# A change to a kernel

A Trainium2 kernel in raw Bass. Each change is traced through the code before it is run; then its result is given, and at the end why.

## The inputs

From the reference program:

~~~python
D_MODEL = 2048
BATCH = 1
SEQ = 512
DEPTH = 1
DEC_BATCH = 1
DEC_SEQ = 32
PAST_LEN = 512
CHUNK = 64
RMS_EPS = 1e-6
GDN_HEADS = 8
GDN_HEAD_DIM = 128
GDN_WIDTH = GDN_HEADS * GDN_HEAD_DIM
GDN_CONV = 4
GDN_CONV_DIM = 3 * GDN_WIDTH
DIFF_HEADS = 8
DIFF_HEAD_DIM = 64
DIFF_V_DIM = 2 * DIFF_HEAD_DIM
DIFF_QK_WIDTH = DIFF_HEADS * 2 * DIFF_HEAD_DIM
DIFF_WIDTH = DIFF_HEADS * DIFF_V_DIM
ATTN_BLOCK = 128
MEM_TOKENS = 256
MEM_HEADS = 4
MEM_HEAD_DIM = D_MODEL // MEM_HEADS
PEER_HEADS = 8
PEER_N_KEYS = 128
PEER_EXPERTS = PEER_N_KEYS * PEER_N_KEYS
PEER_TOPK = 16
PEER_QUERY_DIM = 256
PEER_HALF = PEER_QUERY_DIM // 2
PEER_BLOCK = 128
IN_SIZES = (GDN_CONV_DIM, GDN_WIDTH, GDN_HEADS, GDN_HEADS, DIFF_QK_WIDTH, DIFF_QK_WIDTH, DIFF_WIDTH, D_MODEL, D_MODEL)
IN_COLS = sum(IN_SIZES)
kernel_name = 'hybrid_stream_gdn_diffattn_peer_step'
~~~

The reference program's inputs, by name, type and shape:

~~~text
x_prompt: float32 [1, 512, 2048]
x_sample: float32 [1, 32, 2048]
cache_diff_k: float32 [1, 1, 512, 8, 128]
cache_diff_v: float32 [1, 1, 512, 8, 128]
state_gdn: float32 [1, 1, 8, 128, 128]
state_conv: float32 [1, 1, 3, 3072]
cache_mem_k: float32 [1, 1, 256, 4, 512]
cache_mem_v: float32 [1, 1, 256, 4, 512]
mem_prompt: float32 [1, 256, 2048]
norm_mix_g: float32 [1, 2048]
w_in: float32 [1, 2048, 11280]
gdn_conv_w: float32 [1, 4, 3072]
gdn_a_log: float32 [1, 8]
gdn_dt_bias: float32 [1, 8]
gdn_norm_g: float32 [1, 128]
diff_lambda_q1: float32 [1, 64]
diff_lambda_k1: float32 [1, 64]
diff_lambda_q2: float32 [1, 64]
diff_lambda_k2: float32 [1, 64]
diff_subln_g: float32 [1, 128]
w_branch_a: float32 [1, 1024, 2048]
w_branch_b: float32 [1, 1024, 2048]
w_out: float32 [1, 2048, 2048]
norm_cross_g: float32 [1, 2048]
norm_mem_g: float32 [1, 2048]
w_mq: float32 [1, 2048, 2048]
w_mk: float32 [1, 2048, 2048]
w_mv: float32 [1, 2048, 2048]
w_mo: float32 [1, 2048, 2048]
norm_ffn_g: float32 [1, 2048]
peer_w_q: float32 [1, 2048, 2048]
peer_sub_keys: float32 [1, 8, 2, 128, 128]
peer_u: float32 [1, 16384, 2048]
peer_v: float32 [1, 16384, 2048]
final_norm_g: float32 [2048]
~~~

## The kernel

This version passes the check below. Parts that the changes do not touch are left out, as marked.

~~~python
from contextlib import ExitStack
import numpy as np
import concourse.bass as bass
from concourse import mybir
F32 = mybir.dt.float32
F32R = mybir.dt.float32r
U32 = mybir.dt.uint32
ACT = mybir.ActivationFunctionType
ALU = mybir.AluOpType
AX = mybir.AxisListType
P = 128
D = 2048
KD = D // P
NP_, NS = 512, 32
NT = NP_ + NS
HN = NT // 2
MEM = 256
HEADS = 8
DH = 128
CH = 64
HP = HEADS // 2
HALF = (slice(0, CH), slice(CH, 2 * CH))
NCH = NP_ // CH
NPAD = NP_ + CH
LEVELS = 6
MH, MD = 4, 512
EPS = 1e-6
NKEY = 128
TOPK = 16
QT = 5
R = 4
TAIL = 128
ND = NT - TAIL
Q_AT = (0, 128, 256, ND, 384)
Q_TAIL = 3
GT = 32
NGT = ND // GT
QUAD = 4
LAM_INIT = 0.2
T_MV, T_MK, T_GDN, T_FILL = 0, 16, 32, 64
T_MERGE, T_OUT, T_MQ, T_MO, T_PQ = 120, 136, 152, 168, 184
# ... lines 42 to 51 stand in the diff
assert GDN_UNITS * (NCH + 1) + ATT_UNITS * HEADS == N_FILL * F_TILE
N_WEIGHTS = T_PQ + 16
# ... lines 54 to 60 stand in the diff
S_BEFORE = S_OAB + 4 * KD
E_ROWS, E_V, E_END = 32, 16 + 128, 16 + 128 + 128
N_BLOCKS = NKEY // 8
ROW_B, ROW_C = 16, 24
ROW_D = ROW_C + 4 * NGT
CONST = {}
_n = 0
for _name, _w in [("ident", P), ("ones", P), ("upper", CH), ("eye", CH), ("strict", CH), ("nstrict", CH),
                  ("levels", LEVELS * CH), ("iota", P), ("eps", 2), ("slopes", HEADS)]:
    CONST[_name] = (_n, _w)
    _n += _w
N_CONST = _n
SMALL = {}
_n = 0
for _name, _w in [("g_mix", KD), ("g_cross", KD), ("g_mem", KD), ("g_ffn", KD), ("g_final", KD),
                  ("g_gdn", 1), ("g_diff", 1), ("dt_bias", 1), ("a_log", 1), ("lambdas", 4 * 64),
                  ("conv_w", 3 * HEADS * 4), ("conv_state", 3 * HEADS * 3)]:
    SMALL[_name] = (_n, _w)
    _n += _w
N_SMALL = _n
def program(nc, t):
    with ExitStack() as ctx:
        def sem(name):
            return ctx.enter_context(nc.semaphore(name))
        base = -(-nc.sbuf_base // 32) * 32
        ring = ctx.enter_context(nc.sbuf_tensor("ring", [P, R, D], F32))
        H = ctx.enter_context(nc.sbuf_tensor("H", [P, KD, NT], F32))
        BIG = 2 * KD * NT
        OAB_N = HEADS * NPAD + HEADS * NT
        arena = ctx.enter_context(nc.sbuf_tensor("arena", [P, BIG + OAB_N], F32))
        TMP_N = 7744
        tmp = ctx.enter_context(nc.sbuf_tensor("tmp", [P, TMP_N], F32))
        const = ctx.enter_context(nc.sbuf_tensor("const", [P, N_CONST], F32))
        small = ctx.enter_context(nc.sbuf_tensor("small", [P, N_SMALL], F32))
        lamb = ctx.enter_context(nc.sbuf_tensor("lamb", [P, 8], F32))
        psum = ctx.enter_context(nc.psum_tensor("psum", [P, 8, 512], F32))
        def view(buf, start, *shape):
            n = int(np.prod(shape))
            v = buf[:, start:start + n]
            if len(shape) == 2:
                v = v.rearrange("p (a b) -> p a b", a=shape[0])
            if len(shape) == 3:
                v = v.rearrange("p (a b c) -> p a b c", a=shape[0], b=shape[1])
            return v, start + n
        def cst(name, rows=P):
            o, w = CONST[name]
            return const[0:rows, o:o + w]
        def sml(name):
            o, w = SMALL[name]
            return small[:, o:o + w]
        ident, ones, iota = cst("ident"), cst("ones"), cst("iota")
        levels = cst("levels").rearrange("p (l c) -> p l c", l=LEVELS)
        eps = cst("eps")[:, 0:1]
        acc = [psum[:, 2 * b:2 * b + 2, 0:HN] for b in range(2)]
        aux = [psum[:, 4 + 2 * b:6 + 2 * b, 0:HN] for b in range(2)]
        X, _ = view(arena, 0, KD, NT)
        M, _ = view(arena, KD * NT, KD, NT)
        OA, _ = view(arena, BIG, HEADS, NPAD)
        OB, _ = view(arena, BIG + HEADS * NPAD, HEADS, NT)
        OC, _ = view(arena, KD * NT, KD, NT)
        Qc4, _ = view(arena, BIG, KD, NT)
        memT, _ = view(arena, BIG, KD, MEM)
        mem_sq, _ = view(arena, KD * NT, KD, MEM)
        stage = [view(tmp, KD * MEM + 1024 * b, 2, 512)[0] for b in range(2)]
        wba, e = view(tmp, KD * MEM + 2048, KD, 64)
        assert e <= TMP_N - 2 * HN
        w_full = [sem(f"w_full{s}") for s in range(R)]
        tile_done = sem("tile_done")
        acc_free = sem("acc_free")
        consts_in, x_in, mem_in = sem("consts_in"), sem("x_in"), sem("mem_in")
# ... lines 131 to 140 left out
        AT_W = TMP_N - 2 * HN - 2 * D
# ... lines 142 to 255 left out
        assert e <= AT_BG, e
        gU, Dd, ET, ES, A, Bl, QKT, Rt, Tt, XS, EG, kg, qd, sqo, oS, rto = (blk[n] for n in (
            "gU", "Dd", "ET", "ES", "A", "Bl", "QKT", "R", "T", "XS", "EG", "kg", "qd", "sqo", "oS", "rto"))
        names = ("p_bg d_gu p_kt p_vt a_kvt p_kk p_g d_dd a_exp d_a p_x a_x p_rt d_r p_ks d_rr "
                 "p_vn a_vn p_o p_s d_s a_o p_oss a_rto d_o").split()
        s = {n: sem("gdn_" + n) for n in names}
        state_in, qkv_out, chunk_in = sem("state_in"), sem("qkv_out"), [sem("chunk_in0"), sem("chunk_in1")]
        ROWS_OUT = 16 * 3
        bX, bG, bK, bQ = (psum[:, i, :] for i in range(2, 6))
        def hc(ap):
            return ap.rearrange("p (h c) -> p h c", c=CH)
        def bW(n):
            return psum[:, 6 + n, :].rearrange("p (h c) -> p h c", c=DH)
        def left(bank):
            return hc(bank[:, 0:HP * CH])
        def right(bank):
            return hc(bank[:, HP * CH:2 * HP * CH])
        both = psum[:, 3:5, 0:HP * CH]
        def by_half(ap):
            return ap.rearrange("p (s h) c -> p s (h c)", s=2)
        e = 0
        ndist, e = view(flat_H, e, 4, NP_)
        kc, e = view(flat_H, e, 1, NP_)
        early, e = view(flat_H, e, 3, NT)
        assert e <= AT_FILL_HI
        late, e = view(flat_H, AT_FILL_HI, 3, NT)
        ndist_s, e = view(flat_H, e, 1, NT)
        rows = [early, late]
        vc, e = view(flat_H, e, 4, DH)
        sc, e = view(flat_H, e, 2, NT)
        pr, e = view(flat_H, e, 1, NT)
        assert e <= KD * NT
        vt, e = view(tmp, 0, QT, DH)
        aT, e = view(tmp, e, 4, P)
        ob, e = view(tmp, e, 1, NT)
        osq, e = view(tmp, e, 1, NT)
        ort, e = view(tmp, e, 2, HN)
        st, e = view(tmp, e, 1, 16)
        assert e <= AT_W
        kc, pr, ob, osq, st = (v[:, 0, :] for v in (kc, pr, ob, osq, st))
        ndist_s = ndist_s[:, 0, :]
        mx, zz, rz = st[:, 0:2], st[:, 2:4], st[:, 4:6]
        g_diff8 = lamb[:, 5:6]
        lam, nlam = lamb[:, 3:4], lamb[:, 4:5]
        at = {n: sem("att_" + n) for n in
              "dist_in cache_in pvt vt s m e a pT aT o obs oss rt done".split()}
        head_in = [sem("head_in0"), sem("head_in1")]
        fill_full, fill_free, fill_out = sem("fill_full"), sem("fill_free"), [sem(f"fill_out{b}") for b in range(F_SLOTS)]
        lam_step = sem("lam_step")
        AT_RING, AT_H, AT_X = 0, R * D, R * D + KD * NT
        AT_M = AT_X + KD * NT
        AT_OAB = AT_M + KD * NT
        AT_TMP = AT_OAB + OAB_N
        def placed(name, offset, shape, dt=F32R):
            v = nc.alloc_sbuf_tensor_at(name, [P] + list(shape), dt, offset=base + 4 * offset)
            return v[tuple(slice(None) for _ in range(1 + len(shape)))]
        def as_f32(ap):
            return ap.bitcast(F32)
        hm_hi, hm_lo = placed("hm_hi", AT_TMP, [KD, MEM]), placed("hm_lo", AT_OAB, [KD, MEM])
        p_hi, p_lo = placed("p_hi", AT_X, [KD, NT]), placed("p_lo", AT_M, [KD, NT])
        w_first = [placed(f"w_first{b}", AT_OAB + HEADS * NPAD + b * D, [D]) for b in range(2)]
        e_lo = [placed(f"e_lo{b}", AT_RING + b * D, [D]) for b in range(R)]
        w_hi = [placed(f"w_hi{b}", AT_TMP + AT_W + b * D, [D]) for b in range(2)]
        h_lo = placed("h_lo", AT_H, [KD, NT])
        h_hi = placed("h_hi", AT_M, [KD, NT])
        m_hi = placed("m_hi", AT_H, [KD, NT])
        m_lo = placed("m_lo", AT_M, [KD, NT])
        oa_hi, oa_lo = placed("oa_hi", AT_H, [HEADS, NT]), placed("oa_lo", AT_OAB, [HEADS, NPAD])
        ob_hi, ob_lo = placed("ob_hi", AT_H + HEADS * NT, [HEADS, NT]), placed("ob_lo", AT_OAB + HEADS * NPAD, [HEADS, NT])
        sq2 = [view(arena, BIG + b * NT, 2, HN)[0] for b in range(2)]
        sqs, _ = view(arena, BIG + 2 * NT, 2, HN)
        f_hi = [placed(f"f_hi{b}", AT_H + AT_FILL_HI + b * D, [D]) for b in range(2)]
        def hi_of(n):
            return w_first[n % 2] if n < T_FILL else f_hi[n % 2] if n <= T_FILL + F_GDN else w_hi[n % 2]
        w_rounded, w_split, src_rounded, src_split = (sem("w_rounded"), sem("w_split"), sem("src_rounded"),
                                                      sem("src_split"))
        x_tile, sq_tile = sem("x_tile"), sem("sq_tile")
        gate2, e = [], 0
        for b in range(2):
            g2, e = view(tmp, e, 2, NT)
            gate2.append(g2)
        assert e <= AT_W
        gate_in = [sem("gate_in0"), sem("gate_in1")]
        gates_ready, merged = sem("gates_ready"), sem("merged")
        x_moved = sem("x_moved")
        x_done = sem("x_done")
        def hregion(start, a, b):
            return view(H[:, :, :].rearrange("p a b -> p (a b)"), start, a, b)
        k_at = [view(tmp, 0, 8, MEM)[0], hregion(0, 8, MEM)[0]]
        v_at, e = [], 8 * MEM
        for b in range(2):
            v, e = hregion(e, 4, MD)
            v_at.append(v)
        assert 8 * MEM <= AT_W
        pm, e = hregion(e, 4, MEM)
        pms, e = hregion(e, 1, MEM)
        pmT, e = hregion(e, 2, NP_)
        pmTs, e = hregion(e, 2, NS)
        mst, e = hregion(e, 1, 16)
        assert e <= KD * NT
        pms, mst = pms[:, 0, :], mst[:, 0, :]
        ca = {n: sem("cross_" + n) for n in
              "qfree s m e p pT T o oev".split()}
        k_in, K_BEFORE, v_in = head_in, 16 * 3 * (HEADS // 2), [sem(f"v_in{b}") for b in range(2)]
        e_raw = [ring[:, b, :] for b in range(R)]
        e_hi = [placed(f"e_hi{b}", AT_X + b * D, [D]) for b in range(2)]
        def hi_slot(n, reg=None):
            return w_hi[n % 2] if reg is None and n < 2 else e_hi[n % 2]
        Htok = view(arena, 2 * D, 1, D)[0][:, 0, :]
        ytok = Htok
        skT, e = view(arena, 3 * D, 2 * HEADS, NKEY)
        gate_t, e = view(arena, e, 1, P)
        hid_t, e = view(arena, e, 1, P)
        coef_t, e = view(arena, e, 1, P)
        gate_t, hid_t, coef_t = gate_t[:, 0, :], hid_t[:, 0, :], coef_t[:, 0, :]
        assert e <= KD * NT
        qps, e = view(arena, BIG, 2, NT)
        cand, e = view(arena, e, QT, TOPK * TOPK)
        tv, e = view(arena, e, QT, 2 * TOPK)
        tif, e = view(arena, e, QT, 2 * TOPK)
        work, e = view(arena, e, QT, NKEY)
        last, e = view(arena, e, 1, NKEY)
        last = last[:, 0, :]
        cwork, e = view(arena, e, QT, TOPK * TOPK)
        bestv, e = view(arena, e, QT, TOPK)
        abf, e = view(arena, e, 2, QT * TOPK)
        eqb, e = view(arena, e, QT * TOPK, TOPK)
        zs, e = view(arena, e, 1, QT * HEADS)
        best, e = view(arena, e, QT, P)
        slots, e = view(arena, e, 3 * QT, P)
        assert e <= BIG + OAB_N, e
        tv4, tif4 = (v.rearrange("p q (s n) -> p q s n", s=2) for v in (tv, tif))
        abf, slots = abf.rearrange("p a (q n) -> p a q n", q=QT), slots.rearrange("p (j q) n -> p j q n", j=3)
        zs = zs[:, 0, :]
        tiu = ctx.enter_context(nc.sbuf_tensor("tiu", [P, QT, 2 * TOPK], U32))
        selu = ctx.enter_context(nc.sbuf_tensor("selu", [P, 3, QT, TOPK], U32))
        eidx = ctx.enter_context(nc.sbuf_tensor("eidx", [P, P], U32))
        pk = {n: sem("peer_" + n) for n in
              "keys_in qs s sev top gexp sl slT slTe eq g gev gfree hTp hTe idx".split()}
        hid, e = view(tmp, 0, 2, ND)
        slotT, e = view(tmp, e, 3, 4 * P)
        OH = []
        for b in range(2):
            oh, e = view(tmp, e, 8, P)
            OH.append(oh.rearrange("p (j n) a -> p j n a", j=2))
        pick_u = [view(tmp, e, 1, D)[0][:, 0, :], view(arena, 3 * D, 1, D)[0][:, 0, :]]
        assert e + D <= TMP_N
        Gs = [view(arena, BIG + b * P * GT, P, GT)[0] for b in range(2)]
        CQ = QUAD * ND
        c_hi = [placed(f"c_hi{b}", AT_TMP + 2 * ND + 2 * b * CQ, [QUAD, ND]) for b in range(2)]
        c_lo = [placed(f"c_lo{b}", AT_TMP + 2 * ND + (2 * b + 1) * CQ, [QUAD, ND]) for b in range(2)]
        assert 2 * ND + 4 * CQ <= TMP_N
        hidv = [view(arena, BIG + 2 * b * CQ, QUAD, ND)[0] for b in range(2)]
        gatv = [view(arena, BIG + (2 * b + 1) * CQ, NGT, QUAD * GT)[0] for b in range(2)]
        assert 4 * CQ <= OAB_N
        pick_v = [view(arena, KD * NT + b * D, 1, D)[0][:, 0, :] for b in range(4)]
        Y = H[:, :, :]
        dense_rows = [view(arena, 3 * D + b * ND, 1, ND)[0][:, 0, :] for b in range(3)]
        dense_sq = view(arena, 3 * D + 3 * ND, 1, ND)[0][:, 0, :]
        tail_sq, e = view(arena, BIG + 4 * CQ, KD, TAIL)
        assert 4 * ND <= D and e <= BIG + OAB_N
        SQ_DENSE = 1 + 2 * (KD - 2)
        flat_root = root.rearrange("p a b -> p (a b)")
        def last_order(n):
            return (n + KD // 2) % KD
        Z = M
        e_in = [sem(f"e_in{b}") for b in range(R)]
        e_end, h_made = sem("e_end"), sem("h_made")
        q_free, hid_free, hid_ready = sem("q_free"), sem("hid_free"), sem("hid_ready")
        hid_out, g_out = [sem("hid_out0"), sem("hid_out1")], [sem("g_out0"), sem("g_out1")]
        u_picked, v_picked = [sem(f"u_picked{b}") for b in range(2)], [sem(f"v_picked{b}") for b in range(4)]
        dotted, hid_act, tail_sum, tail_T = sem("dotted"), sem("hid_act"), sem("tail_sum"), sem("tail_T")
        hidv_in, gatv_in = [sem(f"hidv_in{b}") for b in range(2)], [sem(f"gatv_in{b}") for b in range(2)]
        c_ready, c_rounded, c_split = sem("c_ready"), sem("c_rounded"), sem("c_split")
        y_full, y_free, y_out = sem("y_full"), sem("y_free"), sem("y_out")
        def tail_slots(r):
            if r < ROW_C:
                return range(0)
            if r < ROW_D:
                return range((r - ROW_C) * 3 // 2, (r - ROW_C + 1) * 3 // 2)
            done = 6 * NGT
            return range(min(TAIL, done + (r - ROW_D) * 6 // 5), min(TAIL, done + (r - ROW_D + 1) * 6 // 5))
        def tail_two(r):
            return [*tail_slots(r), *tail_slots(r + 1)]
        ROW_DOTS = max(r for r in range(NKEY) if len(tail_slots(r)))
        block = ctx.enter_context(nc.Block())
        @block.sync
        def _(sp):
            sp.dma_start(const[:, :], t["consts"]).then_inc(consts_in, 16)
            sp.dma_start(small[:, :], t["small"]).then_inc(consts_in, 16)
            sp.dma_start(memT, t["memT"]).then_inc(mem_in, 16)
            for k in range(R):
                sp.dma_start(ring[:, k, :], t["weights"][k]).then_inc(w_full[k], 16)
            sp.dma_start(X, t["xT"]).then_inc(x_in, 16)
            sp.dma_start(wba, t["w_ba"]).then_inc(ba_in, 16)
            def next_tile(i, k):
                return t["weights"][bass.ds(i * R + k, 1)].rearrange("o p n -> p (o n)")
            with sp.Fori(1, T_FILL // R + 1) as i:
                for k in range(R):
                    sp.wait_ge(tile_done, i * R + (k - R + 1))
                    sp.dma_start(ring[:, k, :], next_tile(i, k)).then_inc(w_full[k], 16)
            def load_chunk(c):
                if c < 2:
                    sp.wait_ge(qkv_out, ROWS_OUT * (HEADS + 1))
                    sp.wait_ge(tile_done, done(T_FILL - 1))
                else:
                    sp.wait_ge(s["d_s"], c - 1)
                sp.dma_start(chunk[c % 2], t["qkv"][:, :, c * CH:(c + 1) * CH].rearrange("r p n -> p r n"))\
                    .then_inc(chunk_in[c % 2], 16)
# ... lines 465 to 472 stand in the diff
            with sp.Fori(T_MERGE // R + 1, N_STREAM // R) as i:
                for k in range(R):
                    sp.wait_ge(tile_done, i * R + (k - R + 1 - N_FILL))
                    sp.dma_start(ring[:, k, :], next_tile(i, k)).then_inc(w_full[k], 16)
            def load(n, src, reg=None, per=0):
                if reg is None and n < R:
                    sp.wait_ge(tile_done, N_STREAM - N_FILL - R + n + 1)
                else:
                    sp.wait_ge(e_end, upto(n - R + 1, reg, per))
                sp.dma_start(e_raw[n % R], src).then_inc(e_in[n % R], 16)
            def queries_and_rows(reg=None):
                for j in range(2):
                    query = t["weights"][T_PQ + j] if reg is None else \
                        t["weights"][bass.ds(reg * 2 + (T_PQ + j), 1)].rearrange("o p n -> p (o n)")
                    row = t["uT"][j] if reg is None else \
                        t["uT"][bass.ds(reg * 2 + j, 1)].rearrange("o p n -> p (o n)")
                    load(2 * j, query, reg, 4)
                    load(2 * j + 1, row, reg, 4)
            queries_and_rows()
            with sp.Fori(1, ROW_B // 2) as i:
                queries_and_rows(i)
            for r in range(ROW_B, NKEY - 8):
                load(r + 16, t["uT"][r])
            for b in range(2):
                sp.wait_ge(g_out[b], 16 * ((NGT + 1 - b) // 2))
            def load_quad(k):
                b = k % 2
                sp.wait_ge(hid_out[1], 16 * (QUAD // 2) * (k + 1))
                sp.wait_ge(hid_out[0], 16 * (QUAD // 2) * (k + 1))
                if k >= 2:
                    sp.wait_ge(c_split, k - 1)
                sp.dma_start(hidv[b], t["hid"][QUAD * k:QUAD * k + QUAD].rearrange("r p n -> p r n"))\
                    .then_inc(hidv_in[b], 16)
                sp.dma_start(gatv[b], t["gates"][:, :, QUAD * k:QUAD * k + QUAD, :].rearrange("t p r n -> p t (r n)"))\
                    .then_inc(gatv_in[b], 16)
            for k in range(2):
                load_quad(k)
            for r in range(NKEY - 8, NKEY):
                load(r + 16, t["uT"][r])
            for B in range(N_BLOCKS):
                for half in range(2):
                    for p in range(4):
                        m = 4 * B + p
                        side = half if B % 2 == 0 else 1 - half
                        cols = slice(side * D // 2, (side + 1) * D // 2)
                        n = E_V + 8 * B + 4 * half + p
                        sp.wait_ge(e_end, n - R + 1)
                        sp.dma_start(e_raw[n % R].rearrange("p (r n) -> p r n", r=2),
                                     t["v"][2 * m:2 * m + 2, :, cols].rearrange("r p n -> p r n"))\
                            .then_inc(e_in[n % R], 16)
                    if B < N_BLOCKS - 1:
                        load_quad(2 * B + 2 + half)
            for c in range(4):
                sp.wait_ge(norm_ready, 8 + c + 1)
                sp.dma_start(t["y"][:, 4 * c:4 * c + 4, :], Z[:, 4 * c:4 * c + 4, :]).then_inc(y_out, 16)
            sp.wait_ge(y_out, 64)
        @block.gpsimd
        def _(pool):
            for g in range(4):
                pool.wait_ge(staged, g + 1)
                pool.dma_start(t["mem_v"][:, :, g * 512:(g + 1) * 512], stage[g % 2]).then_inc(stage_out[g % 2], 16)
            for k in range(KD):
                pool.wait_ge(staged, 4 + k + 1)
                pool.dma_start(t["mem_k"][k], stage[k % 2][:, 0, 0:MEM]).then_inc(stage_out[k % 2], 16)
            pool.wait_ge(tile_done, T_GDN)
            nc.gpsimd.memset(xp[:, :, 0:3], 0.0)
            nc.gpsimd.memset(OA[:, :, NT:NPAD], 0.0)
            pool.drain().then_inc(zeroed, 1)
            pool.wait_ge(ba_full, 1)
            nc.gpsimd.memset(BG, 0.0)
# ... lines 543 to 553 left out
            pool.wait_ge(tile_done, done(T_FILL - 1))
            nc.gpsimd.memset(Sp, 0.0).then_inc(zeroed, 1)
            pool.dma_start(t["conv_state"], conv_out).then_inc(outs, 16)
            pool.wait_ge(s["d_s"], NCH)
# ... lines 558 to 560 left out
            pool.wait_ge(s["d_s"], NCH + 1)
# ... lines 562 to 568 left out
            pool.wait_ge(s["d_o"], NCH + 1)
# ... lines 570 to 575 left out
            pool.wait_ge(fill_full, 2 * (F_GDN + 1))
# ... lines 577 to 649 left out
        def _(pe):
# ... lines 651 to 720 left out
            def fill(u, units):
                for u in range(u, u + units):
                    half, k = u // F_HALF, u % F_HALF
                    tile = T_FILL + u // F_TILE
                    if u % F_TILE == 0:
# ... lines 726 to 737 left out
            def gdn_block(c, u):
# ... lines 739 to 741 left out
                u = fill(u, GDN_FILL["c_qb"])
# ... lines 743 to 748 left out
                u = fill(u, GDN_FILL["c_kv"])
# ... lines 750 to 770 left out
                u = fill(u, GDN_FILL["d_gu"])
                wait_first(s["d_gu"], one)
# ... lines 773 to 780 left out
                u = fill(u, GDN_FILL["d_a"])
                wait_first(s["d_a"], one)
# ... lines 783 to 786 left out
                for lv in range(1, LEVELS):
                    u = fill(u, GDN_FILL["d_r"][lv - 1])
                    wait_first(s["d_r"], c * LEVELS + lv)
# ... lines 790 to 794 left out
                    u = fill(u, GDN_FILL["a_x"])
                    wait_first(s["a_x"], c * (LEVELS - 1) + lv)
# ... lines 797 to 805 left out
                if c == NCH:
# ... lines 807 to 812 left out
                u = fill(u, GDN_FILL["d_rr"])
                wait_first(s["d_rr"], one)
# ... lines 815 to 818 left out
                u = fill(u, GDN_FILL["a_vn"])
                wait_first(s["a_vn"], one)
# ... lines 821 to 836 left out
                u = fill(u, GDN_FILL["a_o"])
                pe.wait_ge(s["a_o"], one)
                nc.tensor.matmul(bQ, ones, sqo, start=True, stop=True).then_inc(s["p_oss"], 1)
                return u
            pe.wait_ge(acc_free, freed(T_FILL + 1))
            u = 0
            for c in range(NCH + 1):
                u = gdn_block(c, u)
            pe.wait_ge(s["d_o"], NCH + 1)
            for h in range(HEADS):
# ... lines 847 to 851 left out
                u = fill(u, ATT_FILL["vt"])
                for q in range(QT):
                    if q == 0:
                        wait_first(at["vt"], h + 1)
                    else:
                        wait_first(at["m"], h * 10 + 2 * q)
                    if q == 4:
                        wait_first(at["cache_in"], h * 32 + 32)
                        wait_first(at["obs"], h * 2 + 1)
# ... lines 861 to 870 left out
                    u = fill(u, ATT_FILL["a"][q])
# ... lines 872 to 881 left out
                    u = fill(u, ATT_FILL["aT"][q])
                    wait_first(at["aT"], h * 5 + q + 1)
                    if q < 4:
                        for b in range(q + 1):
                            mm = nc.tensor.matmul(psum[:, 7, q * P:(q + 1) * P], vt[:, b, :], aT[:, b, :],
                                                  start=(b == 0), stop=(b == q))
                    else:
                        for b in range(4):
                            nc.tensor.matmul(psum[:, 7, 0:NS], vc[:, b, :], aT[:, 0, b * NS:(b + 1) * NS],
                                             start=(b == 0), stop=False)
                        mm = nc.tensor.matmul(psum[:, 7, 0:NS], vt[0:NS, 4, :], aT[0:NS, 1, 0:NS],
                                              start=False, stop=True)
                    mm.then_inc(at["o"], 1)
                u = fill(u, ATT_FILL["obs"])
                wait_first(at["obs"], h * 2 + 2)
# ... lines 897 to 901 left out
            def parts(j, k, hi, lo):
                w = w_hi[j % 2][:, k * P:(k + 1) * P], e_lo[(T_MERGE + j) % R][:, k * P:(k + 1) * P]
# ... lines 904 to 917 left out
            for d in range(KD):
# ... lines 919 to 921 left out
                for dst, hi, lo, k0 in ((acc[d % 2], oa_hi, oa_lo, 0), (aux[d % 2], ob_hi, ob_lo, HEADS)):
                    for k in range(HEADS):
                        if d == 0:
                            pe.wait_ge(src_split, S_OAB + k0 + k + 1)
                        w = w_hi[d % 2][:, (k0 + k) * P:(k0 + k + 1) * P], \
# ... lines 927 to 1070 left out
            def pair_tiles(m0, begins, ends, seg):
                for p in range(4):
# ... lines 1073 to 1077 left out
                    for d in range(8):
                        if first:
                            pe.wait_ge(y_free, 8 * seg + d + 1)
                        for r in range(2):
                            cols = slice((r * 8 + d) * P, (r * 8 + d + 1) * P)
                            w_hi, w_lo = e_hi[n % 2][:, cols], e_lo[n % R][:, cols]
                            for j, (w, c) in enumerate(((w_hi, c_hi), (w_hi, c_lo), (w_lo, c_hi))):
# ... lines 1085 to 1115 left out
        def _(act):
            act.wait_ge(consts_in, 32)
            act.wait_ge(mem_in, 16)
            def round_w(n, reg=None):
                tile = n
                act.wait_ge(w_full[tile % R], upto(16 * (tile // R + 1), reg, 16))
                if 2 <= n < T_FILL + 2:
                    act.wait_ge(tile_done, upto(n - 1, reg, 4))
                elif T_FILL + 2 <= n < T_MERGE + 2:
                    act.wait_ge(fill_full, 2 * (n - 1 - T_FILL))
# ... lines 1126 to 1212 left out
            def serve(u, units):
                for half in range(u // F_HALF, (u + units) // F_HALF):
# ... lines 1215 to 1227 left out
                    if b == 1 and n != F_GDN - 1:
                        round_w(T_FILL + n + 2)
                return u + units
            def gdn_block(c, dyn, u):
                one = c + 1
                u = serve(u, GDN_FILL["c_qb"] + GDN_FILL["c_kv"])
# ... lines 1234 to 1237 left out
                u = serve(u, GDN_FILL["d_gu"])
# ... lines 1239 to 1243 left out
                u = serve(u, GDN_FILL["d_a"])
                for lv in range(1, LEVELS):
                    u = serve(u, GDN_FILL["d_r"][lv - 1])
                    act.wait_ge(s["p_x"], c * LEVELS + (lv + 1))
                    nc.scalar.activation(XS, left(bX), ACT.Copy).then_inc(s["a_x"], 1)
                    u = serve(u, GDN_FILL["a_x"])
                u = serve(u, GDN_FILL["d_rr"])
                act.wait_ge(s["p_vn"], one)
                nc.scalar.activation(VN, bW(1), ACT.Copy).then_inc(s["a_vn"], 1)
                u = serve(u, GDN_FILL["a_vn"])
                act.wait_ge(s["p_o"], one)
                nc.scalar.activation(by_half(sqo), both, ACT.Square).then_inc(s["a_o"], 1)
                nc.scalar.activation(by_half(oS), both, ACT.Copy)
                u = serve(u, GDN_FILL["a_o"])
# ... lines 1258 to 1263 left out
            for c in range(NCH + 1):
                u = gdn_block(c, slice(c * CH, (c + 1) * CH), u)
            act.wait_ge(s["d_o"], NCH + 1)
            act.wait_ge(outs, 48)
            round_w(T_FILL + F_GDN + 1)
            for h in range(HEADS):
                act.wait_ge(at["pvt"], h + 1)
                nc.scalar.activation(vt[:, 0:4, :], psum[:, 6, :].rearrange("p (b n) -> p b n", b=4), ACT.Copy)
                nc.scalar.activation(vt[0:NS, 4, :], psum[0:NS, 7, 0:P], ACT.Copy).then_inc(at["vt"], 1)
                u = serve(u, ATT_FILL["vt"])
                for q in range(QT):
# ... lines 1275 to 1281 left out
                    u = serve(u, ATT_FILL["a"][q])
                    act.wait_ge(at["pT"], h * 5 + q + 1)
                    if q < 4:
                        nc.scalar.activation(aT[:, 0:q + 1, :],
                                             psum[:, 6, 0:w].rearrange("p (b n) -> p b n", n=P),
                                             ACT.Copy).then_inc(at["aT"], 1)
                    else:
                        nc.scalar.activation(aT[0:NS, 1, 0:NS], psum[0:NS, 6, P:P + NS], ACT.Copy)
                        nc.scalar.activation(aT[:, 0, :], psum[:, 6, 0:P], ACT.Copy).then_inc(at["aT"], 1)
                    u = serve(u, ATT_FILL["aT"][q])
                    if q == 3:
                        act.wait_ge(at["o"], h * 5 + 4)
                        act.wait_ge(at["done"], h)
                        nc.scalar.activation(ob[:, 0:NP_], psum[:, 7, :], ACT.Copy).then_inc(at["obs"], 1)
# ... lines 1296 to 1300 left out
                nc.scalar.activation(osq[:, NP_:NT], ob[:, NP_:NT], ACT.Square).then_inc(at["obs"], 1)
                u = serve(u, ATT_FILL["obs"])
# ... lines 1303 to 1478 left out
        def _(dve):
# ... lines 1480 to 1489 left out
            def split_w(n, reg=None):
                slot = n % R
                dve.wait_ge(w_rounded, upto(n + 1, reg, 4))
                nc.vector.tensor_tensor(e_lo[slot], ring[:, slot, :], as_f32(hi_of(n)), ALU.subtract)\
                    .then_inc(w_split, 1)
# ... lines 1495 to 1505 left out
            split_w(0)
            split_w(1)
# ... lines 1508 to 1515 left out
            split_mem(3)
            for n in range(2, T_GDN + 2):
                split_w(n)
                if 3 <= n < 6:
                    mix_add(dve, n - 2)
                if n == 6:
                    mix_last(dve)
                if n == 10:
                    dve.wait_ge(root_ready, 2)
                    nc.vector.reciprocal(root, root)
                    dve.drain()
                if 11 <= n < 15:
                    normed(X, H, sml("g_mix"), root, HN, n - 11)
                if n >= T_MK + 2:
                    k = n - T_MK - 2
                    dve.wait_ge(src_rounded, S_MIX + k + 1)
                    nc.vector.tensor_tensor(p_lo[:, k, :], H[:, k, :], as_f32(p_hi[:, k, :]), ALU.subtract)\
                        .then_inc(src_split, 1)
            dve.wait_ge(lam_step, 2)
            nc.vector.tensor_tensor(lamb[:, 3:4], lamb[:, 2:3], lamb[:, 3:4], ALU.subtract)
            dve.drain()
            nc.vector.tensor_scalar(nlam, lamb[:, 3:4], -1.0, -LAM_INIT, ALU.mult, ALU.add)
            dve.wait_ge(ba_parts, 1)
            gr = BG[32:40, 0:NT]
            nc.vector.tensor_tensor(gr, gr, bgt[32:40, 0:NT], ALU.add)
            dve.drain()
            nc.vector.tensor_scalar(gr, gr, lamb[32:40, 6:7], -1.0, ALU.mult, ALU.mult).then_inc(ba_done, 1)
            cw = sml("conv_w")
            for b in range(2):
                dve.wait_ge(stage_out[b], 16 * 10)
            def first_rows(i, last):
                at_w = T_GDN + (4 * i if last else 0)
                reg = None if last else i
                for j in range(3):
                    n = NP_ + 3 + NS
                    dve.wait_ge(raw_ready, i * 4 + (j + 1))
                    nc.vector.tensor_scalar(yc[:, j, :], xp[:, j, 0:n], cw[:, bass.ds(i * 12 + 4 * j, 1)], None,
                                            ALU.mult)
                    for tap in range(1, 4):
                        dve.drain()
                        nc.vector.scalar_tensor_tensor(
                            out=yc[:, j, :], in0=xp[:, j, tap:tap + n],
                            scalar=cw[:, bass.ds(i * 12 + (4 * j + tap), 1)], in1=yc[:, j, :],
                            op0=ALU.mult, op1=ALU.add)
                    cs = conv_out[:, bass.ds(i, 1), 6 * j:6 * j + 6].rearrange("p o n -> p (o n)")
                    nc.vector.tensor_copy(cs[:, 0:3], xp[:, j, NP_:NP_ + 3])
                    nc.vector.tensor_copy(cs[:, 3:6], xp[:, j, NT + 3:NT + 6])
                    dve.drain().then_inc(conv_done, 1)
                    split_w(at_w + j + 2, reg)
                dve.wait_ge(qk_root, i + 1)
                nc.vector.reciprocal(rqk[:, 0:2, 0:NT], rqk[:, 0:2, 0:NT])
                dve.drain()
                for j in range(2):
                    nc.vector.scalar_tensor_tensor(out=cq[:, j, :], in0=cq[:, j, :],
                                                   scalar=DH ** -0.5 if j == 0 else 1.0,
                                                   in1=rqk[:, j, 0:NT], op0=ALU.mult, op1=ALU.mult)
                dve.drain().then_inc(qk_done, 1)
                split_w(at_w + 5, reg)
            with dve.Fori(0, HEADS - 1) as i:
                first_rows(i, False)
            first_rows(HEADS - 1, True)
            beta3 = bg[:, 0:HP].unsqueeze(2)
            def over_heads(mask):
                return mask.unsqueeze(1).to_broadcast([P, HP, CH])
            def gdn_block(c, dyn):
                one = c + 1
                Qc, Kc = chunk[c % 2][:, 0:HEADS, :], chunk[c % 2][:, HEADS:2 * HEADS, :]
                dve.wait_ge(s["p_bg"], one)
                nc.vector.tensor_copy(bg, bX[:, 0:CH])
                dve.drain()
# ... lines 1586 to 1592 stand in the diff
                nc.vector.tensor_tensor(Dd, right(bX), gcol.unsqueeze(2).to_broadcast([P, HP, CH]), ALU.subtract)
                dve.drain()
                nc.vector.tensor_tensor(ET, Dd, over_heads(cst("upper")), ALU.mult)
                nc.vector.tensor_tensor(ES, Dd, over_heads(cst("nstrict")), ALU.mult)
                dve.drain().then_inc(s["d_dd"], 1)
                dve.wait_ge(s["a_exp"], one)
                dve.wait_ge(s["p_kk"], one)
                nc.vector.tensor_tensor(ES, ES, over_heads(cst("strict")), ALU.mult)
                nc.vector.tensor_tensor(ET, ET, over_heads(cst("upper")), ALU.mult)
                dve.drain()
                nc.vector.tensor_tensor(A, left(bQ), ES, ALU.mult)
                dve.drain()
                nc.vector.tensor_tensor(A, A, beta3.to_broadcast([P, HP, CH]), ALU.mult)
                dve.drain()
                nc.vector.tensor_tensor(Bl, A, over_heads(levels[:, 0, :]), ALU.mult)\
                    .then_inc(s["d_a"], 1)
                nc.vector.tensor_tensor(QKT, right(bQ), ET, ALU.mult)
                dve.wait_ge(s["a_kvt"], c * 2 + 2)
                nc.vector.tensor_tensor(kd, Kt, ek.unsqueeze(2).to_broadcast([P, HP, DH]), ALU.mult)
                nc.vector.tensor_tensor(kg, Kc, EG, ALU.mult)
                nc.vector.tensor_tensor(qd, Qc, EG, ALU.mult)
                idh = over_heads(cst("eye"))
                dve.wait_ge(s["p_x"], c * LEVELS + 1)
                nc.vector.tensor_tensor(Rt, idh, left(bX), ALU.subtract)
                nc.vector.tensor_tensor(Tt, idh, Bl, ALU.subtract)
# ... lines 1618 to 1624 stand in the diff
                    nc.vector.tensor_tensor(Tt, Tt, left(bK), ALU.subtract)
                    if lv + 1 < LEVELS:
# ... lines 1627 to 1639 stand in the diff
                nc.vector.tensor_tensor(Sp, Sp, EG[:, :, CH - 1:CH].to_broadcast([P, HEADS, DH]), ALU.mult)
                dve.drain()
                nc.vector.tensor_tensor(Sp, Sp, psum[:, 6:8, :].rearrange("p s (h c) -> p (s h) c", c=DH), ALU.add)
                dve.drain().then_inc(s["d_s"], 1)
                dve.wait_ge(s["a_rto"], one)
                nc.vector.reciprocal(rto, rto)
                dve.drain()
                nc.vector.tensor_tensor(oS, oS, rto, ALU.mult)
                dve.drain()
                nc.vector.scalar_tensor_tensor(out=OA[:, :, dyn], in0=oS, scalar=sml("g_gdn"), in1=OA[:, :, dyn],
                                               op0=ALU.mult, op1=ALU.mult)
                dve.drain().then_inc(s["d_o"], 1)
            dve.wait_ge(zeroed, 3)
            for c in range(NCH + 1):
                gdn_block(c, slice(c * CH, (c + 1) * CH))
            dve.wait_ge(at["dist_in"], 16)
            slopes = cst("slopes")
            def head_norm(h):
                dst = OB[:, bass.ds(h, 1), :].rearrange("p o (h n) -> p (o h) n", n=HN)
                dve.wait_ge(at["rt"], h + 1)
                nc.vector.reciprocal(ort, ort)
                dve.drain()
                nc.vector.scalar_tensor_tensor(out=dst, in0=ob.rearrange("p (h n) -> p h n", n=HN), scalar=g_diff8,
                                               in1=ort, op0=ALU.mult, op1=ALU.mult).then_inc(at["done"], 1)
            def split_tiles(h, q):
                for k in range(1, N_FILL - F_GDN + 1):
                    if UNITS_AT[QT * h + q] <= F_TILE * k - 12 < UNITS_AT[QT * h + q + 1]:
                        split_w(T_FILL + F_GDN + k)
            def attention_head(h):
                slope = slopes[:, h:h + 1]
                for q in range(QT):
                    w = P * (q + 1) if q < 4 else NT
                    rows = P if q < 4 else NS
                    if h == 0 and q == 4:
                        dve.wait_ge(at["dist_in"], 32)
                    for m in range(2):
                        dve.wait_ge(at["s"], h * 10 + (2 * q + m + 1))
                        if q < 4:
                            nc.vector.scalar_tensor_tensor(
                                out=sc[:, m, 0:w], in0=ndist[:, q, 0:w], scalar=slope, in1=psum[:, 4 + m, 0:w],
                                op0=ALU.mult, op1=ALU.add)
                        else:
                            nc.vector.scalar_tensor_tensor(
                                out=sc[0:NS, m, 0:NP_], in0=ndist_s[0:NS, 0:NP_], scalar=slope[0:NS],
                                in1=psum[0:NS, 4 + m, :], op0=ALU.mult, op1=ALU.add)
                            nc.vector.scalar_tensor_tensor(
                                out=sc[0:NS, m, NP_:NT], in0=ndist_s[0:NS, NP_:NT], scalar=slope[0:NS],
                                in1=psum[0:NS, 7 - m, 64 * m:64 * m + NS], op0=ALU.mult, op1=ALU.add)
                        dve.drain()
                        nc.vector.tensor_reduce(mx[0:rows, m:m + 1], sc[0:rows, m, 0:w], AX.X, ALU.max, negate=True)\
                            .then_inc(at["m"], 1)
                    dve.wait_ge(at["e"], h * 10 + (2 * q + 2))
                    nc.vector.reciprocal(rz[0:rows, :], zz[0:rows, :])
                    dve.drain()
                    nc.vector.tensor_tensor(rz[0:rows, 1:2], rz[0:rows, 1:2], nlam[0:rows], ALU.mult)
                    nc.vector.tensor_scalar(sc[0:rows, 0, 0:w], sc[0:rows, 0, 0:w], rz[0:rows, 0:1], None, ALU.mult)
                    dve.drain()
                    nc.vector.scalar_tensor_tensor(out=pr[0:rows, 0:w], in0=sc[0:rows, 1, 0:w],
                                                   scalar=rz[0:rows, 1:2], in1=sc[0:rows, 0, 0:w],
                                                   op0=ALU.mult, op1=ALU.add).then_inc(at["a"], 1)
                    if q == 0 and h:
                        head_norm(h - 1)
                    split_tiles(h, q)
            for h in range(HEADS):
                attention_head(h)
            head_norm(HEADS - 1)
            split_w(T_MERGE + 1)
            def split_src(lo, src, hi, k, n):
                dve.wait_ge(src_rounded, n + k + 1)
# ... lines 1709 to 1715 left out
            for d in range(KD):
# ... lines 1717 to 1725 left out
                split_w(W_MERGE + d + 2)
# ... lines 1727 to 1734 left out
            for d in range(KD):
                residual(d, T_OUT)
                split_w(W_MERGE + KD + d + 2)
# ... lines 1738 to 1749 left out
            for d in range(KD):
# ... lines 1751 to 1753 left out
                split_w(W_MERGE + 2 * KD + d + 2)
# ... lines 1755 to 1773 left out
            for d in range(KD):
                residual(d, T_MO)
                if d + 2 < KD:
                    split_w(W_MERGE + 3 * KD + d + 2)
# ... lines 1778 to 2075 left out
def lay_out(i):
# ... lines 2077 to 2084 left out
    for j in range(3):
        stream[T_GDN + j:T_FILL:4] = qkv_t[8 * j:8 * j + 8]
    stream[T_GDN + 3:T_FILL:4] = z_t
    for j, w in enumerate((dq_t, dk_t, dv_t)):
        stream[T_FILL + j:T_FILL + F_GATE:3] = w
    stream[T_FILL + F_GATE:T_FILL + F_GATE + KD] = ga_t
    stream[T_FILL + F_GATE + KD:T_MERGE] = gb_t
# ... lines 2092 to 2156 left out
~~~

## The check

Each version is built for the chip and then run in the instruction-level simulator with its race detector on. The run must end, and the outputs must be finite and agree with the reference within bounds. A version can fail by a data race, a semaphore race, a deadlock, NaN or inf, wrong values, a read of memory that it has not written, or a refusal by the build. The simulator fills memory that was never written with NaN and refuses most reads of bytes that still belong to an earlier tile.

## Change 1, to the kernel above

~~~diff
--- before.py
+++ after.py
@@ -42,10 +42,11 @@
 N_STREAM = T_PQ
 N_FILL, F_GATE = T_MERGE - T_FILL, 24
 F_TILE, F_HALF, F_SLOTS = 2 * KD, KD, 2
-GDN_FILL = {"c_qb": 8, "c_kv": 16, "d_gu": 4, "d_a": 26, "d_r": (8, 7, 7, 7, 7), "a_x": 4, "d_rr": 9,
-            "a_vn": 5, "a_o": 4}
-ATT_FILL = {"vt": 6, "a": (10, 9, 11, 13, 13), "aT": (2, 2, 2, 5, 2), "obs": 5}
-GDN_UNITS, ATT_UNITS = 128, 80
+GDN_FILL = {"c_qb": 8, "c_kv": 20, "d_gu": 4, "d_a": 16, "d_r": (5, 5, 5, 5, 5), "a_x": 2, "d_rr": 6,
+            "a_vn": 4, "a_o": 3}
+ATT_FILL = {"vt": 12, "a": (14, 12, 14, 16, 17), "aT": (8, 4, 3, 6, 4), "obs": 6}
+F_CHUNK = 3
+GDN_UNITS, ATT_UNITS = F_CHUNK * F_TILE, 116
 assert sum(GDN_FILL[k] for k in ("c_qb", "c_kv", "d_gu", "d_a", "d_rr", "a_vn", "a_o")) \
     + sum(GDN_FILL["d_r"]) + 5 * GDN_FILL["a_x"] == GDN_UNITS
 assert ATT_FILL["vt"] + sum(ATT_FILL["a"]) + sum(ATT_FILL["aT"]) + ATT_FILL["obs"] == ATT_UNITS
@@ -54,7 +55,7 @@
 UNITS_AT = [ATT_UNITS * h + ATT_FILL["vt"] + sum(ATT_FILL["a"][0:q]) + sum(ATT_FILL["aT"][0:q])
             for h in range(HEADS) for q in range(QT)] + [ATT_UNITS * HEADS]
 W_MERGE = T_MERGE
-F_GDN = 4 * (NCH + 1)
+F_GDN = F_CHUNK * (NCH + 1)
 W_BEFORE = W_MERGE + T_PQ - T_MERGE
 S_MEM, S_MIX, S_OAB = 0, 4, 4 + KD
 S_M, S_H, S_OC = S_OAB + KD, S_OAB + 2 * KD, S_OAB + 3 * KD
@@ -465,8 +466,8 @@
             load_chunk(0)
             load_chunk(1)
             for tile in range(T_FILL + R, T_MERGE + R):
-                c = (tile - R - T_FILL) // 4 + 1
-                if (tile - R - T_FILL) % 4 == 0 and 2 <= c <= NCH:
+                c = (tile - R - T_FILL) // F_CHUNK + 1
+                if (tile - R - T_FILL) % F_CHUNK == 0 and 2 <= c <= NCH:
                     load_chunk(c)
                 sp.wait_ge(fill_full, 2 * (tile - R - T_FILL + 1))
                 sp.dma_start(ring[:, tile % R, :], t["weights"][tile]).then_inc(w_full[tile % R], 16)
@@ -1586,7 +1587,7 @@
                 nc.vector.tensor_tensor(gU, bg[:, 32:32 + HP].unsqueeze(2).to_broadcast([P, HP, CH]),
                                         over_heads(cst("upper")), ALU.mult).then_inc(s["d_gu"], 1)
                 if c:
-                    split_w(T_FILL + 4 * c + 1)
+                    split_w(T_FILL + F_CHUNK * c + 1)
                 dve.wait_ge(s["p_g"], one)
                 nc.vector.tensor_copy(gcol, bX[:, CH:CH + HP])
                 dve.drain()
@@ -1618,7 +1619,7 @@
                 dve.drain()
                 nc.vector.tensor_tensor(Bl, A, over_heads(levels[:, 1, :]), ALU.mult)\
                     .then_inc(s["d_r"], 1)
-                split_w(T_FILL + 4 * c + 2)
+                split_w(T_FILL + F_CHUNK * c + 2)
                 for lv in range(1, LEVELS):
                     dve.wait_ge(s["p_rt"], c * (LEVELS - 1) + lv)
                     nc.vector.tensor_tensor(Rt, Rt, left(bG), ALU.subtract)
@@ -1627,13 +1628,12 @@
                         nc.vector.tensor_tensor(Bl, A, over_heads(levels[:, lv + 1, :]), ALU.mult)
                     dve.drain().then_inc(s["d_r"], 1)
                     if lv == 2:
-                        split_w(T_FILL + 4 * c + 3)
+                        split_w(T_FILL + F_CHUNK * c + 3)
                 dve.wait_ge(s["p_ks"], one)
                 nc.vector.tensor_tensor(Vt, Vt, bW(0), ALU.subtract)
                 dve.drain()
                 nc.vector.tensor_tensor(Vt, Vt, beta3.to_broadcast([P, HP, DH]), ALU.mult)\
                     .then_inc(s["d_rr"], 1)
-                split_w(T_FILL + 4 * c + 4)
                 dve.wait_ge(s["p_s"], one)
                 if c == NCH:
                     dve.wait_ge(state_in, 16)
~~~

### Trace

1. The diff, hunk by hunk.
 - Fill tables: `GDN_FILL`, `ATT_FILL` and the unit counts change (128 to 96 per GDN block, 80 to 116 per head), and `F_CHUNK = 3` is added. These pace `fill`, `serve` and `UNITS_AT`.
 - `F_GDN = F_CHUNK * (NCH + 1)`: this count also feeds `hi_of`, `serve`, `round_w(T_FILL + F_GDN + 1)`, the pool wait on `fill_full` and `split_tiles`.
 - SP loop: the chunk load comes every 3 tiles (ring slots, `chunk`, `w_full`).
 - DVE: `split_w` offsets `F_CHUNK * c + 1, 2, 3`; the fourth split is removed (`w_rounded`, `w_split`, `e_lo`).

2. The sums. GDN: 8+20+4+16+6+4+3 = 61, plus 25, plus 5*2 = 10, gives 96 = 3*32. Attention: 12 + 73 + 25 + 6 = 116. Total: 96*9 + 116*8 = 864 + 928 = 1792 = 56*32. The asserts close.

3. Is every tile split once and in order? `first_rows(HEADS - 1, True)` has `at_w` = 60 and ends with `split_w(65)`. Block 0 splits 66 and 67. Block 1 splits 68, 69, 70. Block 8 splits 89, 90, 91. `split_tiles` takes k = 1..29, tiles 92..120. Its points 32k-12 run from 20 to 916, inside `UNITS_AT` = 12, 34, 50, 67, 89, 128, ..., 928. `split_w(T_MERGE + 1)` follows with 121. The order holds without the fourth split.

4. Can the splits block PE in a GDN block? Tile 3c+1 is needed at block unit 32, which is 8+20+4, the start of the `d_a` fill. DVE issues that split right after incrementing `d_gu`. Tile 3c+2 is needed at unit 64. The fills run `d_a` 32..48, then 48..53, 53..55, 55..60, 60..62, 62..67, so unit 64 lies in the `lv` = 3 fill, after the split of 3c+2. Tile 3c+3 is split at `lv == 2`. ACT rounds it after tile 3c+1 ends at unit 64, in its `lv` = 3 `serve`. DVE has by then issued the third `d_r` increment of the block, so PE and ACT can reach that point. No cycle in the printed lines.

5. Can they block in attention? For head 0, tile 92 is needed at unit 32. The q=0 fills are `a` 12..26 and `aT` 26..34, and DVE splits 92 after `at["a"]`, which precedes the `aT` fill. Tile 93 is needed at unit 64: point 52 falls in q=2 (50..67), and the `aT[2]` fill starts at 64. Tile 94 is needed at 96: point 84 is in q=3 (67..89). Tile 95 is needed at 128: point 116 is in q=4. No cycle.

6. SP loads. Tiles 68, 69, 70 wait for `fill_full` 2, 4, 6. At tile 71, (71-68)//3+1 = 2, so `load_chunk(2)` waits for `d_s` >= 1. Block 0 needs tiles only up to 68, so block 0 can finish. The last load, c = 8, is at tile 89, waiting `d_s` >= 7; block 7 splits up to tile 88. This closes too.

7. `F_GDN` goes from 36 to 27, so its parity changes. `hi_of(n)` returns `f_hi[n % 2] if n <= T_FILL + F_GDN`. The last tile kept in `f_hi` is used in attention rather than in GDN, because GDN consumes fill tiles 0..`F_GDN`-1. Before, that was tile 100, hence `f_hi[0]`. Now it is tile 91, hence `f_hi[1]`. Does anything live in `f_hi[1]` when head 0 starts?

8. Addresses in words from `AT_FILL_HI` inside H. `f_hi[b]` is placed at `AT_H + AT_FILL_HI + b * D`: `f_hi[0]` is 0..2048, `f_hi[1]` is 2048..4096. The attention views are:
 - `late` = 3*544: 0..1632
 - `ndist_s`: 1632..2176
 - `vc` = 4*128: 2176..2688
 - `sc` = 2*544: 2688..3776
 - `pr`: 3776..4320

 Formerly the surviving tile shared bytes with `late` and most of `ndist_s` only; `sc`, `pr` and `vc` lay over `f_hi[1]`, whose last tile, 99, belonged to GDN. Now `sc`, `vc` and part of `pr` lie over tile 91's high part. The view `flat_H` is defined in omitted lines; its name and the use of `AT_FILL_HI` both for `late` and in `placed` on `AT_H` make it H flattened.

9. Is tile 91 still being read when `sc` is written? PE's attention counter starts at fill unit 864 = 27*32, unit 0 of tile 91. The `vt` fill takes its units 0..11. After the scores, PE runs `fill(u, ATT_FILL["a"][q])`, units 12..25, then `aT[0]`, units 26..31 and two of tile 92. With `F_HALF` = 16, `half, k = u // F_HALF, u % F_HALF` walks all 16 k blocks again for units 16..31. Those units need the same weights.

10. DVE at h=0, q=0 waits only for `at["s"]` >= 1 and >= 2, then writes `out=sc[:, m, 0:w]` with w = 128. For m=0 these are words 2688..2816, which is `f_hi[1]` columns 640..768, exactly block k=5. For m=1 they are 3232..3360, columns 1184..1312, in blocks 9 and 10. PE's units 21, 25 and 26 read those blocks. Does any wait hold `sc` back until tile 91 is spent? The printed wait on `fill_full` 2*(F_GDN+1) = 56 is on the pool queue, and the DVE head path has none between `at["dist_in"]` >= 16 and the `sc` write. Could `dist_in` >= 16 itself follow `fill_full` 56? The DMA that raises it is in omitted lines. It cannot be so gated: the first scores go through `sc`, and they lie behind this same wait. PE reaches tile 91's last units only after its `wait_first` lines and the q=0 softmax, whose `at["a"]` must come from DVE before `at["pT"]` and the `aT` fill. Gating would be a hang rather than an order.

11. DVE and PE have separate instruction streams, and the Trainium skill's architecture overview says they synchronize only through semaphores. A score completion covers PE work issued before it; units 12 and later are issued after, so nothing printed orders the `sc` write against their reads of block 5. The write is also meant to happen while the `a` fill runs, so the overlap is the ordinary schedule. Had the order been fixed with DVE first, the fill product of tile 91, a gate weight (27 >= `F_GATE` = 24), would take scores as weights.

12. Other users of those bytes: `vc` at 2176..2688 covers `f_hi[1]` columns 128..640. Its load is in omitted lines and is not judged. Tile 91's split reads `hi_of(91)` in block 8, before attention, and is safe. Tiles from 92 on use `w_hi`; `round_w(92)` comes after `d_o` and `outs`, as the moved `F_GDN` requires.

13. Weighing. Sums, order of splits, chunk loads and progress all close. The fault is the odd `F_GDN`, which leaves tile 91 in `f_hi[1]` under `sc` while PE still streams it. It is met at the first score block of head 0, as a DVE write against unordered PE reads of the same SBUF bytes. The forecast is a race report; wrong gate values would be the later symptom, and a hang the less likely one if an omitted wait gates the start.

Verdict before the run: it fails with a data race (chance of passing: 4 in 100).

### Result

The version failed with a data race.

~~~text
RaceCondition: Single-core race (core 0)
READ(f_hi1_70) without proper synchronization with prior op WRITE(H) that updates att_cache_in to 32, but this READ only waited on att_cache_in >= 0. The prior op is SDMA packets on SWDGE queue 0 (qPoolDynamic) engines 0,1,2,3,4,5,6,7,8,9,10,11,12,13,14,15 (#56 on engine 0).
Prior Instruction I-1128 :  PL DMACopy out=[dt.float32@H_set+6368:[[8704, 128], [1, 512]]] in=[dt.float32@in_cache_v_set:[[512, 128], [1, 512]]] queue=qPoolDynamic mode=Copy oob_is_err=True cce_op=AluOpType.bypass single_packet=False ant_dge_precooked=False  update:S[att_cache_in]+=16
Current Instruction I-9309 :  PE Matmult out=[dt.float32@psum_set:[[4096, 128], [1, 272]]] in=[dt.float32r@p_hi_51_set+544:[[8704, 128], [1, 272]], dt.float32r@f_hi1_70_set+128:[[2048, 128], [1, 128]]] start_tensor_calc=False stop_tensor_calc=False tile_size=(128, 128) tile_position=(0, 0) 
~~~

## Trying a fix

Steps 7 to 10 found this fault; the message shows the first victim as the `vc` load of step 12. I-1128 writes 512 words at `H_set+6368`, raising `att_cache_in`; PE's I-9309 reads `f_hi1_70` from column 128. The surviving tile needs the slot under `late` and `ndist_s`, hence placement by parity of `F_GDN`.

~~~diff
--- before.py
+++ after.py
@@ -326,5 +326,5 @@
         sq2 = [view(arena, BIG + b * NT, 2, HN)[0] for b in range(2)]
         sqs, _ = view(arena, BIG + 2 * NT, 2, HN)
-        f_hi = [placed(f"f_hi{b}", AT_H + AT_FILL_HI + b * D, [D]) for b in range(2)]
+        f_hi = [placed(f"f_hi{b}", AT_H + AT_FILL_HI + (b + F_GDN) % 2 * D, [D]) for b in range(2)]
         def hi_of(n):
             return w_first[n % 2] if n < T_FILL else f_hi[n % 2] if n <= T_FILL + F_GDN else w_hi[n % 2]
~~~

With `F_GDN` = 27, `f_hi[1]` lies at words 0..2048 and `f_hi[0]` at 2048..4096. Tile 91 then shares bytes only with `late` and `ndist_s`, likely loaded behind `fill_full` 56; tile 90 is spent before `d_o` reaches `NCH + 1`. No space or count changes. The new risk is tile 64, now rounded first into the upper slot, where a left-out view of the earlier phase could still live. A second parity fault in `w_hi` is possible but less likely. Chance of passing: 77 in 100.

The patched version passed the check.

The pass confirms the placement: tile 91 now avoids `vc`, `sc` and `pr`. It also shows no clash at tile 64, the risk that the forecast named. The pool wait on `fill_full` as the guard of `late` and `ndist_s` stays a guess at left-out lines. The patch cures the fault, adds no wait, and gives up neither overlap nor part of the change. No printed line needs the same mend. The patched version was not run on a chip.

## Why change 1 failed

The deciding rule is the placement arithmetic in the code. Before the change an even `F_GDN` of 36 put tile 100 in `f_hi[0]`, which ends below `vc`; that placement, not a wait, kept the tile clear of `vc` and `sc`. The Trainium skill's DMA page says that a DMA waits only on its issuing sequencer, before dispatch, and the message reports the `vc` load and PE's read as unordered. A wait by PE on `att_cache_in` would not help, because tile 91 has to be read before the load replaces its bytes. On a chip cached V values or scores can therefore replace the high part of gate weights. That outcome is inferred; no version was run on a chip.

The trace in hindsight. The forecast of a race was right, and steps 7 to 9 decided it. Step 13 is false in "It is met at the first score block of head 0, as a DVE write": the reported pair is the DMA into `vc` against PE's read of block k=1. Step 12 had the right columns, 128..640, but left `vc` unjudged because its load is left out; the result settles that doubt. The `sc` overlap of step 10 follows from the code but was not reported.

To carry over. When a tile count that bounds a phase changes parity, find which two-slot buffer holds the tile crossing into the next phase, and add up which of that phase's views and DMA targets share its bytes.
